# A change to a kernel

A Trainium2 kernel in raw Bass. Each change is traced through the code before it is run; then its result is given, and at the end why.

## The inputs

From the reference program:

~~~python
D_MODEL = 1024
BATCH = 1
SEQ = 512
DEPTH = 1
CHUNK = 64
MEM_LEN = 256
MIX_DIM = D_MODEL
GLA_HEADS = 4
GLA_DV = MIX_DIM // 2 // GLA_HEADS
GLA_DK = GLA_DV // 2
GLA_GATE_RANK = 16
GLA_TAU = 16.0
SB_HEADS = 8
SB_HD = MIX_DIM // 2 // SB_HEADS
SB_BLOCK = 128
MEM_HEADS = 4
MEM_HD = D_MODEL // MEM_HEADS
N_EXPERTS = 32
TOP_K = 4
D_EXPERT = D_MODEL
SWIGLU_LIMIT = 7.0
SWIGLU_ALPHA = 1.702
EXPERT_BLOCK = 128
EPS = 1e-5
Q_G = GLA_HEADS * GLA_DK
V_G = GLA_HEADS * GLA_DV
SB_W = SB_HEADS * SB_HD
IN_SPLITS = (Q_G, Q_G, V_G, GLA_GATE_RANK, V_G, SB_W, SB_W, SB_W)
IN_DIM = sum(IN_SPLITS)
IN_OFFSETS = tuple(int(v) for v in np.cumsum(IN_SPLITS)[:-1])
kernel_name = "hybrid_gla_stickbreak_moe_block"
_drawn_inputs = setup_inputs
def setup_inputs(seed: int = 0) -> dict:
    key = jax.random.key(seed)
    ks = jax.random.split(key, 24)
    def nrm(k, shape, scale):
        return jax.random.normal(k, shape, jnp.float32) * scale
    def gain(k, shape):
        return 1.0 + 0.05 * jax.random.normal(k, shape, jnp.float32)
    L = DEPTH
    return {
        'x': nrm(ks[0], (BATCH, SEQ, D_MODEL), 1.0),
        'mem': nrm(ks[1], (BATCH, MEM_LEN, D_MODEL), 1.0),
        'g_mix': gain(ks[2], (L, D_MODEL)),
        'w_in': nrm(ks[3], (L, D_MODEL, IN_DIM), D_MODEL ** -0.5),
        'w_gla_gate': nrm(ks[4], (L, GLA_GATE_RANK, Q_G), GLA_GATE_RANK ** -0.5),
        'b_gla_gate': nrm(ks[5], (L, Q_G), 0.5),
        'g_gla_head': gain(ks[6], (L, GLA_DV)),
        'w_out': nrm(ks[7], (L, MIX_DIM, D_MODEL), MIX_DIM ** -0.5),
        'g_mem_q': gain(ks[8], (L, D_MODEL)),
        'g_mem_kv': gain(ks[9], (L, D_MODEL)),
        'w_mq': nrm(ks[10], (L, D_MODEL, MEM_HEADS * MEM_HD), D_MODEL ** -0.5),
        'w_mk': nrm(ks[11], (L, D_MODEL, MEM_HEADS * MEM_HD), D_MODEL ** -0.5),
        'w_mv': nrm(ks[12], (L, D_MODEL, MEM_HEADS * MEM_HD), D_MODEL ** -0.5),
        'w_mo': nrm(ks[13], (L, MEM_HEADS * MEM_HD, D_MODEL), (MEM_HEADS * MEM_HD) ** -0.5),
        'g_ffn': gain(ks[14], (L, D_MODEL)),
        'w_router': nrm(ks[15], (L, D_MODEL, N_EXPERTS), D_MODEL ** -0.5),
        'b_router': nrm(ks[16], (L, N_EXPERTS), 0.01),
        'w_gu': nrm(ks[17], (L, N_EXPERTS, D_MODEL, 2 * D_EXPERT), D_MODEL ** -0.5),
        'b_gu': nrm(ks[18], (L, N_EXPERTS, 2 * D_EXPERT), 0.02),
        'w_down': nrm(ks[19], (L, N_EXPERTS, D_EXPERT, D_MODEL), D_EXPERT ** -0.5),
        'b_down': nrm(ks[20], (L, N_EXPERTS, D_MODEL), 0.02),
        'g_final': gain(ks[21], (D_MODEL,)),
    }
def setup_inputs(seed=0):
    import zlib
    import numpy as np
    out = dict(_drawn_inputs(seed))
    spreads = {}
    factors = {'b_gu': 5.846, 'b_down': 6.682}
    for name, (base, spread) in spreads.items():
        noise = np.random.default_rng([zlib.crc32(name.encode()), seed]).standard_normal(out[name].shape)
        drawn = base * np.exp(spread * noise) if base else spread * noise
        out[name] = __import__('jax').numpy.asarray(drawn.astype(out[name].dtype))
    for name, factor in factors.items():
        out[name] = (out[name] * factor).astype(out[name].dtype)
    return out
~~~

## The kernel

This version passes the check below. Parts that the changes do not touch are left out, as marked.

~~~python
from contextlib import ExitStack
import numpy as np
import concourse.bass as bass
from concourse import mybir
F32 = mybir.dt.float32
F32R = mybir.dt.float32r
I32 = mybir.dt.int32
U32 = mybir.dt.uint32
ALU = mybir.AluOpType
ACT = mybir.ActivationFunctionType
AX = mybir.AxisListType
P = 128
T = 512
TT = T // P
D = 1024
KT = D // P
# ... lines 17 to 24 left out
E = 32
K = 4
C = 96
OVER = T // C
MAX_ITEMS = E + T * K // C
COLS = MAX_ITEMS + 1
PADS = C
LIMIT = 7.0
ALPHA = 1.702
QG, KG, VG, GLR, RG, QS, KS, VS = 0, 256, 512, 1024, 1040, 1552, 2064, 2576
class Banks:
    def __init__(self):
        self.names, self.bank, self.taker, self.before = [], {}, {}, {}
        self.last, self.next = {}, 0
    def add(self, name, taker, pool=tuple(range(8))):
        b = pool[self.next % len(pool)]
        self.next += 1
        self.before[name] = self.last.get(b)
        self.last[b] = name
# ... lines 44 to 87 left out
        for half in range(2):
# ... lines 89 to 103 left out
        for half in range(2):
# ... lines 105 to 112 left out
        for half in range(2):
# ... lines 114 to 119 left out
def build(nc, x, mem, g_mix, w_in, w_gla_gate, b_gla_gate, g_gla_head, w_out, g_mem_q, g_mem_kv,
# ... lines 121 to 124 left out
    with ExitStack() as ctx:
        def sb(name, shape, dt=F32):
            return ctx.enter_context(nc.sbuf_tensor(name, shape, dt))
        def sem(name):
            return ctx.enter_context(nc.semaphore(name))
        ring = sb("ring", [P, 6, 4096])
        scratch = ring[:, 4:6, :].rearrange("p a b -> p (a b)")
        x_at = nc.sbuf_base
# ... lines 133 to 135 left out
        h_at = nc.sbuf_base
        H = sb("H", [P, KT, T])
        mix_at = nc.sbuf_base
        MIX = sb("MIX", [P, KT, T])
        v_at = nc.sbuf_base
# ... lines 141 to 145 left out
        q_at = nc.sbuf_base
        QGb = sb("QGb", [P, 1024])
        KDb = sb("KDb", [P, 1024])
# ... lines 149 to 151 left out
        ident = sb("ident", [P, P])
# ... lines 153 to 155 left out
        before = sb("before", [P, P])
# ... lines 157 to 160 left out
        bguT = sb("bguT", [P, 16, E])
        gcols = sb("gcols", [P, 4 * KT + 1])
# ... lines 163 to 221 left out
        n_items_f = VSb[:, 672:673]
# ... lines 223 to 231 left out
        slot_gate = KDb[0:C, 0:COLS]
        acc_f = KDb[0:C, COLS:2 * COLS]
        acc_row = KDb[0:C, 108:108 + COLS].bitcast(I32)
# ... lines 235 to 240 stand in the diff
        bias_cur = KDb[:, 296:312]
        src_f = KDb[0:C, 320:320 + COLS]
        iota_c = KDb[:, 400:400 + C]
        x_rows = H[0:C, 0:2, :].rearrange("p a b -> p (a b)")
        y_rows = H[0:C, 2:4, :].rearrange("p a b -> p (a b)")
        g_fin = H[:, 4:6, :].rearrange("p a b -> p (a b)")
        fl = MIX[:, :, :].rearrange("p a b -> p (a b)")
# ... lines 248 to 258 stand in the diff
        w_glr_lo = nc.alloc_sbuf_tensor_at("w_glr_lo", [P, KT, 16], F32R, offset=glr_at)
# ... lines 260 to 269 stand in the diff
        s_const = sem("constants_built")
        s_x = [sem(f"x_tile_loaded_{i}") for i in range(TT)]
        s_gain = sem("gain_rows_loaded")
# ... lines 273 to 281 left out
        s_w = [sem(f"ring_slot_loaded_{s}") for s in range(6)]
# ... lines 283 to 311 left out
        s_rowsout = sem("rows_stored")
# ... lines 313 to 317 left out
        s_gatee = sem("gates_by_expert_ready")
        s_onehot = sem("tile_pick_onehots_ready")
        s_items = sem("items_ready")
# ... lines 321 to 339 stand in the diff
        s_out = sem("output_stored")
        class Chain:
            def __init__(self, engine, semaphore):
                self.engine, self.sem, self.n = engine, semaphore, 0
            def inc(self, ins):
                self.n += 1
                ins.then_inc(self.sem, 1)
            def wait(self):
                self.engine.wait_ge(self.sem, self.n)
            def link(self, ins):
                self.inc(ins)
                self.wait()
        def wait_filled(eng, name):
            eng.wait_ge(s_full, plan.filled(name))
# ... lines 354 to 357 left out
        def slot(s):
            return ring[:, s, :].rearrange("p (k c) -> p k c", k=KT)
        LOADS = [
# ... lines 361 to 369 left out
        LOADED = [sum(s == l[0] for l in LOADS) for s in range(6)]
        SLOT_FREED = {0: ("y2", 3, 1), 1: ("y2", 3, 1), 2: ("y2", 3, 0), 3: ("y2", 3, 0),
                      4: ("oc", 3, 1), 5: ("oc", 3, 1)}
        SPLITS = {
# ... lines 374 to 384 left out
        def chunk_part(name, lo):
            return ring_r[:, SPLITS[name][0 if lo else 2], :].rearrange("p (k c) -> p k c", k=KT)
        HI_ORDER = ([("hT", k) for k in range(KT)] + [("glr",), ("mix", 4), ("mix", 5), ("mix", 6)]
                    + [("gT", f) for f in range(4)] + [("mix", 7)]
                    + [("mT", k) for k in range(KT)] + [("h2T", k) for k in range(KT)]
                    + [("oc", h, dt) for h in range(MEM_HEADS) for dt in range(2)])
        def hi_count(name):
# ... lines 392 to 413 stand in the diff
            for i in range(TT):
                sp.dma_start(X[:, i, :], x[0, i * P:(i + 1) * P, :]).then_inc(s_x[i], 16)
            for n, (s, src, after) in enumerate(LOADS):
                if n == X_AGAIN:
                    for i in range(TT):
                        wait_filled(sp, ("rg", 3))
                        sp.dma_start(X[:, i, :], x[0, i * P:(i + 1) * P, :]).then_inc(s_x[i], 16)
                if after is not None:
                    wait_filled(sp, after)
                sp.dma_start(slot(s), src).then_inc(s_w[s], 16)
# ... lines 424 to 443 stand in the diff
            for i in range(TT):
                sp.wait_ge(s_fout, i + 1)
                sp.dma_start(out[0, i * P:(i + 1) * P, :], xn[:, i, :]).then_inc(s_out, 16)
            sp.wait_ge(s_out, 16 * TT)
        @block.tensor
        def _(pe):
            mm = nc.tensor.matmul
# ... lines 451 to 472 left out
                def transpose(k, i):
                    return nc.tensor.transpose(bank((stage, k))[:, i * P:(i + 1) * P],
                                               src[:, i, k * P:(k + 1) * P], ident[:, :])
# ... lines 476 to 588 left out
            def sb_seg(h, i, skip=0):
                bk, col, _ = SB_SEG[i]
# ... lines 591 to 599 left out
            def sb_suffix(h):
                pe.wait_ge(s_sbspm, h + 1)
                sp_ = sb_sp[h % 2]
                for i in range(TT):
                    for i2 in range(i, TT):
                        o = SB_SEG[i2][2]
                        last = mm(sb_seg(h, i, i2 - i), lhsT=(neg_tri if i2 == i else neg_ones)[:, :],
                                  rhs=sp_[:, o:o + T - i2 * P], start=False, stop=True,
                                  skip_group_check=True)
# ... lines 609 to 748 left out
            for i in range(TT):
                for half in range(2):
# ... lines 751 to 759 left out
                    b = begin(("bd", i, half))
                    done(mm(b, lhsT=gate_eT[i * E:(i + 1) * E, :],
# ... lines 762 to 810 stand in the diff
            go = nc.scalar.activation
            nc.scalar.preload_act_table_set("natural_log_exp_and_others")
            for n, g in enumerate((g_mix, g_mem_q, g_mem_kv, g_ffn)):
# ... lines 814 to 824 left out
            def norm_rows(base, col):
                for i in range(TT):
# ... lines 827 to 829 left out
                    go(xn[:, i, :], X[:, i, :], ACT.Copy,
                       scale=rstd[:, col + i:col + i + 1]).then_inc(s_xn, 1)
# ... lines 832 to 845 left out
            def split_hi(name, u):
                s, nth, _, used = SPLITS[name]
# ... lines 848 to 1002 left out
            for k in range(KT):
                wait_filled(act, ("mT", k // 2))
                go(mT_hi[:, k, :], bank(("mT", k // 2))[:, (k % 2) * 256:(k % 2) * 256 + 256], ACT.Copy,
                   scale=gcols[:, 2 * KT + k:2 * KT + k + 1]).then_inc(s_ahi, 1)
# ... lines 1007 to 1031 left out
            for i in range(TT):
                for hp in range(2):
                    act.wait_ge(s_smax, 2 * i + hp + 1)
                    b = bank(("sc", i, hp))
                    for u in range(2):
                        h = 2 * hp + u
                        c = 4 * i + h
                        ins = go(probs[:, i, h, :], b[:, u * 256:(u + 1) * 256], ACT.Exp,
                                 bias=neg_max[:, c:c + 1], accum_out=row_sum[:, c:c + 1])
# ... lines 1041 to 1047 left out
            for h in range(MEM_HEADS):
                for dt in range(2):
                    wait_filled(act, ("oc", h, dt))
                    go(H_hi[:, 2 * h + dt, :], bank(("oc", h, dt)), ACT.Copy).then_inc(s_ahi, 1)
# ... lines 1052 to 1055 left out
            for k in range(1, KT, 2):
                scaled_by_gain(("h3T", k), H[:, k, :], 3, k)
            act.wait_ge(s_negv, 1)
            for i in range(TT):
                ins = go(gate4[:, i, :], top_v[:, i, 0:K], ACT.Exp, bias=neg_v0[:, i:i + 1],
                         accum_out=gsum[:, i:i + 1])
# ... lines 1062 to 1102 stand in the diff
                power_half(rstd[:, i:i + 1], ssq[:, i:i + 1], D).then_inc(s_fss, 1)
        @block.vector
        def _(dve):
# ... lines 1106 to 1119 left out
            for i in range(TT):
# ... lines 1121 to 1123 left out
                if i == 2:
                    wait_filled(dve, ("gcols",))
                    took(("gcols",), v.tensor_copy(gcols[:, 0:4 * KT], bank(("gcols",))[:, 0:4 * KT]))
# ... lines 1127 to 1170 left out
            def gla_gate(tp):
                dve.wait_ge(s_ogr, tp + 1)
                dve.wait_ge(s_rgd, 2 * tp + 2)
                for i in (2 * tp, 2 * tp + 1):
                    for h in range(4):
                        c = 16 + 4 * i + h
                        ins = v.scalar_tensor_tensor(og[:, i, h, :], og[:, i, h, :], rstd[:, c:c + 1],
# ... lines 1178 to 1181 left out
            def fill(g):
                if plan.taker[g] != "dve":
                    if g == ("gs", 1):
                        for j in range(2):
                            wait_emptied(dve, ("gs", j))
                        for i in range(2):
                            ins = v.tensor_tensor(kd[:, 2 * i:2 * i + 2, :], kd[:, 2 * i:2 * i + 2, :],
# ... lines 1189 to 1415 left out
            for i in range(TT):
# ... lines 1417 to 1426 left out
                v.tensor_tensor(pick_rhs[:, tile, 1, :], in_item[:, tile, :],
                                over(gate4[:, i, :], COLS), ALU.mult).then_inc(s_onehot, 1)
            ch.inc(v.tensor_copy(item_e[:, 0:E], iota_e))
            no = MAX_ITEMS - E
            ch.link(v.tensor_tensor(over_m[:, 0:no, :], over_upto.unsqueeze(1).broadcast_to([P, no, E]),
                                    iota_o[:, 0:no].unsqueeze(2).broadcast_to([P, no, E]), ALU.is_le))
# ... lines 1433 to 1439 stand in the diff
            ch.link(v.tensor_copy(slot_gate, b[:, COLS:2 * COLS]))
            ch.inc(v.tensor_copy(acc_row, acc_f))
            ch.link(v.tensor_scalar_min(src_f, acc_f, float(T - 1)))
            ch.link(v.tensor_copy(src_row, src_f))
            dve.sem_inc(s_items, 1)
            for i in range(TT):
                for half in range(2):
                    wait_filled(dve, ("bd", i, half))
                    o = half * 512
                    took(("bd", i, half), v.tensor_tensor(X[:, i, o:o + 512], X[:, i, o:o + 512],
# ... lines 1450 to 1512 stand in the diff
                v.scalar_tensor_tensor(xn[:, i, :], X[:, i, :], rstd[:, i:i + 1], g_fin, ALU.mult,
                                       ALU.mult).then_inc(s_fout, 1)
        @block.gpsimd
        def _(pool):
# ... lines 1517 to 1519 left out
            pool.sem_inc(s_eps, 1)
# ... lines 1521 to 1568 left out
            pool.sem_inc(s_const, 1)
            pool.wait_ge(s_items, 1)
            n = pool.value_load(n_items_i[0:1, 0:1], min_val=E, max_val=MAX_ITEMS)
            def gather(t):
                if isinstance(t, int) and t == 0:
                    ch.link(g.tensor_copy(gather_idx, src_row[:, 0:1]))
                else:
                    pool.wait_ge(s_xt, t)
                    g.tensor_copy(gather_idx, src_row[:, bass.ds(t, 1)]).then_inc(s_gidx, 1)
                pool.wait_ge(s_rowsout, 16 * TT)
                if not (isinstance(t, int) and t == 0):
                    pool.wait_ge(s_gidx, t)
# ... lines 1581 to 1602 stand in the diff
        "w_down", "b_down", "g_final"]
def kernel(**inputs):
# ... lines 1605 to 1616 left out
~~~

## The check

Each version is built for the chip and then run in the instruction-level simulator with its race detector on. The run must end, and the outputs must be finite and agree with the reference within bounds. A version can fail by a data race, a semaphore race, a deadlock, NaN or inf, wrong values, a read of memory that it has not written, or a refusal by the build. The simulator fills memory that was never written with NaN and refuses most reads of bytes that still belong to an earlier tile. The race detector takes semaphore waits and drains, with what follows from them, as order. Queue order serves between TensorE's matmuls and transposes, except in the row-tile case below; on another engine it does not order a compute instruction's write after an earlier compute instruction's read, whatever the distance. It also counts as data races, when nothing orders them, two engines on one PSUM bank and 32-partition quadrant, reads included; two matmuls from different row tiles of one tiling mode into one bank and quadrant; and two Pool instructions in which different Q7 cores both read or both write the same 16 partitions, the cores being counted from each operand's start partition. A wait on an engine's compute instruction covers its earlier compute instructions. Most reads of SBUF or PSUM bytes last written under another tensor's name are refused, padding included.

## Change 1, to the kernel above

~~~diff
--- before.py
+++ after.py
@@ -235,6 +235,8 @@
         src_row = KDb[0:C, 164:164 + COLS].bitcast(I32)
         item_expert = KDb[:, 220:220 + 64].bitcast(I32)
         n_items_i = KDb[:, 284:285].bitcast(I32)
+        last_item_i = KDb[:, 285:286].bitcast(I32)
+        late_item_i = KDb[:, 289:290].bitcast(I32)
         gather_idx = KDb[0:C, 286:287].bitcast(I32)
         scatter_idx = KDb[0:C, 287:288].bitcast(I32)
         gate_cur = KDb[0:C, 288:289]
@@ -248,11 +250,12 @@
         pick_rhs = fl[:, 0:32 * COLS].rearrange("p (n two m) -> p n two m", n=16, two=2)
         in_item = fl[:, 32 * COLS:48 * COLS].rearrange("p (n m) -> p n m", n=16)
         in_slot = STb[:, 512:512 + 16 * C].rearrange("p (n c) -> p n c", n=16)
-        xsT = fl[:, 0:768].rearrange("p (k c) -> p k c", k=KT)
-        act_f = fl[:, 768:1152].rearrange("p (k c) -> p k c", k=4)
-        gate_h = fl[:, 1536:1920].rearrange("p (k c) -> p k c", k=4)
-        lin_h = fl[:, 1920:2304].rearrange("p (k c) -> p k c", k=4)
-        sig_h = fl[:, 2304:2688].rearrange("p (k c) -> p k c", k=4)
+        gate_h = fl[:, 0:384].rearrange("p (k c) -> p k c", k=4)
+        sig_h = fl[:, 384:768].rearrange("p (k c) -> p k c", k=4)
+        lin_h = fl[:, 768:1536].rearrange("p (k c) -> p k c", k=KT)
+        xs_next = fl[:, 1536:2304].rearrange("p (k c) -> p k c", k=KT)
+        xsT = fl[:, 2304:3072].rearrange("p (k c) -> p k c", k=KT)
+        lin_rows = H[0:C, 6:8, :].rearrange("p a b -> p (a b)")
         ring_r = nc.alloc_sbuf_tensor_at("ring_split", [P, 6, 4096], F32R, offset=ring_at)
         H_hi = nc.alloc_sbuf_tensor_at("H_hi", [P, KT, T], F32R, offset=h_at)
         H_lo = nc.alloc_sbuf_tensor_at("H_lo", [P, KT, T], F32R, offset=x_at)
@@ -260,10 +263,12 @@
         MIX_lo = nc.alloc_sbuf_tensor_at("MIX_lo", [P, KT, T], F32R, offset=mix_at)
         mT_hi = nc.alloc_sbuf_tensor_at("mT_hi", [P, KT, M], F32R, offset=vg_at)
         mT_lo = nc.alloc_sbuf_tensor_at("mT_lo", [P, KT, M], F32R, offset=q_at)
-        wd_hi = nc.alloc_sbuf_tensor_at("wd_hi", [P, KT, D], F32R, offset=x_at)
-        wd_lo = nc.alloc_sbuf_tensor_at("wd_lo", [P, KT, D], F32R, offset=v_at)
-        act_hi = nc.alloc_sbuf_tensor_at("act_hi", [P, KT, C], F32R, offset=h_at + 3 * D * 4)
-        act_lo = nc.alloc_sbuf_tensor_at("act_lo", [P, KT, C], F32R, offset=q_at)
+        w_hi = [nc.alloc_sbuf_tensor_at("w_hi_a", [P, 2, 2, D], F32R, offset=x_at + 4096 * 4),
+                nc.alloc_sbuf_tensor_at("w_hi_x", [P, 2, 2, D], F32R, offset=x_at)]
+        act_hi = nc.alloc_sbuf_tensor_at("act_hi", [P, KT, C], F32R, offset=v_at)
+        act_lo = nc.alloc_sbuf_tensor_at("act_lo", [P, KT, C], F32R, offset=v_at + 768 * 4)
+        xs_hi = nc.alloc_sbuf_tensor_at("xs_hi", [P, KT, C], F32R, offset=v_at + 1536 * 4)
+        xs_lo = nc.alloc_sbuf_tensor_at("xs_lo", [P, KT, C], F32R, offset=v_at + 2304 * 4)
         psum = ctx.enter_context(nc.psum_tensor("psum", [P, 8, 512], F32))
         def bank(name):
             return psum[:, plan.bank[name], :]
@@ -321,19 +326,32 @@
         s_gidx = sem("gather_index_ready")
         s_xrow = sem("item_rows_gathered")
         s_xt = sem("item_rows_transposed")
-        s_xs = sem("item_xT_ready")
-        s_gu = sem("item_gu_bank_filled")
-        s_gut = sem("item_gu_half_taken")
-        s_gmin = sem("item_gate_clamped")
-        s_sig = sem("item_exp_ready")
-        s_actT = sem("item_act_half_ready")
-        s_whi = sem("item_down_hi_ready")
-        s_wlo = sem("item_down_lo_ready")
-        s_y = sem("item_y_filled")
+        s_m = [sem(f"item_chunk_loaded_{j}") for j in range(12)]
+        s_lhi = sem("lin_chunk_hi_ready")
+        s_llo = sem("lin_chunk_lo_ready")
+        s_lused = sem("lin_chunk_multiplied")
+        s_gused = sem("gate_chunk_multiplied")
+        s_dhi = sem("down_chunk_hi_ready")
+        s_dlo = sem("down_chunk_lo_ready")
+        s_dused = sem("down_chunk_multiplied")
+        s_g0 = sem("gate_first_half_filled")
+        s_gmin = sem("gate_half_clamped")
+        s_sig = sem("gate_half_sigmoid_ready")
+        s_linrow = sem("lin_rows_ready")
+        s_lt = sem("lin_rows_transposed")
+        s_ltt = sem("lin_transposes_taken")
+        s_actf = sem("act_half_ready")
+        s_acthi = sem("act_half_hi_ready")
+        s_actlo = sem("act_half_lo_ready")
+        s_xnext = sem("next_xT_ready")
+        s_xhi = sem("xT_hi_ready")
+        s_xlo = sem("xT_lo_ready")
+        s_xs = sem("xT_in_place")
         s_gcur = sem("item_gate_column_ready")
         s_yrow = sem("item_y_rows_ready")
         s_sidx = sem("scatter_index_ready")
         s_scat = sem("item_rows_added")
+        s_yfree = sem("item_y_rows_scattered")
         s_mstep = sem("item_dve_step")
         s_fss = sem("final_square_sum_ready")
         s_fout = sem("final_rows_ready")
@@ -392,22 +410,24 @@
             return HI_ORDER.index(name) + 1
         def wait_slot(eng, s, nth):
             eng.wait_ge(s_w[s], 16 * nth)
-        ITEM = [(0, "gate0"), (1, "lin0"), (4, "gate1"), (5, "lin1"), (2, "down0"), (3, "down1")]
-        def chunk_source(e, what):
-            if what == "gate0":
-                return w_gu[0, e, :, 0:512].rearrange("(k p) c -> p k c", p=P)
-            if what == "gate1":
-                return w_gu[0, e, :, 512:1024].rearrange("(k p) c -> p k c", p=P)
-            if what == "lin0":
-                return w_gu[0, e, :, 1024:1536].rearrange("(k p) c -> p k c", p=P)
-            if what == "lin1":
-                return w_gu[0, e, :, 1536:2048].rearrange("(k p) c -> p k c", p=P)
-            h = 0 if what == "down0" else 512
-            return w_down[0, e, h:h + 512, :].rearrange("(k p) c -> p k c", p=P)
-        def chunk_place(s, what):
-            if what.startswith("down"):
-                return ring[:, s, :].rearrange("p (k c) -> p k c", k=4)
-            return slot(s)
+        def ring_half(tile, j):
+            return tile[:, j // 2, (j % 2) * 2048:(j % 2) * 2048 + 2048].rearrange("p (k c) -> p k c", k=2)
+        def lin_w(c):
+            return ring_half(ring, 8 + c)
+        def lin_lo(c):
+            return ring_half(ring_r, 8 + c)
+        def gate_w(c):
+            return ring_half(ring, 4 + c)
+        def down_w(c):
+            return ring_half(ring, c)
+        def down_lo(c):
+            return ring_half(ring_r, c)
+        def chunk_hi(c):
+            return w_hi[c // 2][:, c % 2, :, :]
+        def gu_rows(e, c, a):
+            return w_gu[0, e, 256 * c:256 * c + 256, a:a + D].rearrange("(k p) c -> p k c", p=P)
+        def down_rows(e, c):
+            return w_down[0, e, 256 * c:256 * c + 256, :].rearrange("(k p) c -> p k c", p=P)
         block = ctx.enter_context(nc.Block())
         @block.sync
         def _(sp):
@@ -424,20 +444,45 @@
             for i in range(TT):
                 sp.wait_ge(s_xn, 2 * TT + i + 1)
                 sp.dma_start(rows_dram[i * P:(i + 1) * P, :], xn[:, i, :]).then_inc(s_rowsout, 16)
-            for s, what in ITEM:
-                wait_filled(sp, SLOT_FREED[s])
-                sp.dma_start(chunk_place(s, what), chunk_source(0, what)).then_inc(s_w[s], 16)
+            def load_lin(e, c):
+                sp.dma_start(lin_w(c), gu_rows(e, c, D)).then_inc(s_m[8 + c], 16)
+            def load_gate(e, c):
+                sp.dma_start(gate_w(c), gu_rows(e, c, 0)).then_inc(s_m[4 + c], 16)
+            def load_down(e, c):
+                sp.dma_start(down_w(c), down_rows(e, c)).then_inc(s_m[c], 16)
+            for c in range(4):
+                wait_filled(sp, SLOT_FREED[4 + c // 2])
+                load_lin(0, c)
+            for c in range(4):
+                wait_filled(sp, SLOT_FREED[2 + c // 2])
+                load_gate(0, c)
+            for c in range(4):
+                wait_filled(sp, SLOT_FREED[c // 2])
+                load_down(0, c)
             sp.wait_ge(s_items, 1)
             n = sp.value_load(n_items_i[0:1, 0:1], min_val=E, max_val=MAX_ITEMS)
-            with sp.Fori(1, n) as t:
+            m = sp.value_load(last_item_i[0:1, 0:1], min_val=E - 1, max_val=MAX_ITEMS - 1)
+            for c in range(4):
+                sp.wait_ge(s_lused, c + 1)
+                load_lin(1, c)
+            for c in range(4):
+                sp.wait_ge(s_gused, c + 1)
+                load_gate(1, c)
+            with sp.Fori(2, n) as t:
                 e = sp.value_load(item_expert[0:1, bass.ds(t, 1)], min_val=0, max_val=E - 1)
-                for j, (s, what) in enumerate(ITEM):
-                    if j < 4:
-                        sp.wait_ge(s_gu, 4 * t - 3 + j)
-                    else:
-                        sp.wait_ge(s_whi, 4 * t - 4 + 2 * (j - 3))
-                        sp.wait_ge(s_wlo, 4 * t - 4 + 2 * (j - 3))
-                    sp.dma_start(chunk_place(s, what), chunk_source(e, what)).then_inc(s_w[s], 16)
+                d = sp.value_load(item_expert[0:1, bass.ds(t - 1, 1)], min_val=0, max_val=E - 1)
+                for c in range(4):
+                    sp.wait_ge(s_lused, 4 * t - 3 + c)
+                    load_lin(e, c)
+                for c in range(4):
+                    sp.wait_ge(s_gused, 4 * t - 3 + c)
+                    load_gate(e, c)
+                    sp.wait_ge(s_dused, 4 * t - 3 + c)
+                    load_down(d, c)
+            d = sp.value_load(item_expert[0:1, bass.ds(m, 1)], min_val=0, max_val=E - 1)
+            for c in range(4):
+                sp.wait_ge(s_dused, 4 * m + c + 1)
+                load_down(d, c)
             sp.wait_ge(s_scat, 16 * n)
             for i in range(TT):
                 sp.dma_start(X[:, i, :], acc_dram[i * P:(i + 1) * P, :]).then_inc(s_x[i], 16)
@@ -762,49 +807,95 @@
                             rhs=bdown[i * E:(i + 1) * E, half * 512:(half + 1) * 512],
                             start=True, stop=True))
             wait_emptied(pe, ("bd", 3, 1))
+            G0, G1, L0, T0, Y0 = 0, 1, 2, 4, 6
+            TERMS = ((0, 0), (0, 1), (1, 0))
             def item_transpose(t):
-                pe.wait_ge(s_xrow, 16 * (t + 1))
+                pe.wait_ge(s_xrow, 16 * t + 16)
                 for k in range(KT):
-                    last = nc.tensor.transpose(psum[:, 4 + k // 4, (k % 4) * C:(k % 4 + 1) * C],
+                    last = nc.tensor.transpose(psum[:, T0 + k // 4, (k % 4) * C:(k % 4 + 1) * C],
                                                x_rows[:, k * P:(k + 1) * P], ident[0:C, 0:C])
                 last.then_inc(s_xt, 1)
-            def item_up(t):
-                first = isinstance(t, int)
-                pe.wait_ge(s_xs, t + 1)
-                for j, (s, _) in enumerate(ITEM[:4]):
-                    pe.wait_ge(s_w[s], 16 * (LOADED[s] + 1 + t))
-                    if not first:
-                        pe.wait_ge(s_gut, 2 * t - 1 + j // 2)
-                    for f in range(4):
-                        for k in range(KT):
-                            last = mm(psum[:, j, f * C:(f + 1) * C], lhsT=slot(s)[:, k, f * P:(f + 1) * P],
-                                      rhs=xsT[:, k, :], start=k == 0, stop=k == KT - 1)
-                    last.then_inc(s_gu, 1)
-            def item_down(t, first=False):
-                if not first:
-                    pe.wait_ge(s_yrow, t)
-                for fk in range(KT):
-                    if fk % 4 == 0:
-                        pe.wait_ge(s_actT, 2 * t + 1 + fk // 4)
-                    if fk % 2 == 0:
-                        pe.wait_ge(s_whi, 4 * t + fk // 2 + 1)
-                        pe.wait_ge(s_wlo, 4 * t + fk // 2 + 1)
-                    for n, (a, w) in enumerate(((act_hi, wd_hi), (act_hi, wd_lo), (act_lo, wd_hi))):
-                        for half in range(2):
-                            last = mm(psum[0:C, 6 + half, :], lhsT=a[:, fk, :],
-                                      rhs=w[:, fk, half * 512:(half + 1) * 512],
-                                      start=fk == 0 and n == 0, stop=fk == KT - 1 and n == 2)
-                last.then_inc(s_y, 1)
+            def lin_transpose(t):
+                pe.wait_ge(s_linrow, t + 1)
+                pe.wait_ge(s_xnext, t + 1)
+                for f in range(KT):
+                    last = nc.tensor.transpose(psum[:, T0 + f // 4, (f % 4) * C:(f % 4 + 1) * C],
+                                               lin_rows[:, f * P:(f + 1) * P], ident[0:C, 0:C])
+                last.then_inc(s_lt, 1)
+            def gate_block(dst, k, f, q):
+                return mm(psum[:, dst, q * C:(q + 1) * C], lhsT=gate_w(k // 2)[:, k % 2, f * P:(f + 1) * P],
+                          rhs=xsT[:, k, :], start=k == 0 and q == 0, stop=k == KT - 1,
+                          skip_group_check=True)
+            def lin_and_gate(t):
+                pe.wait_ge(s_xlo, t + 1)
+                if not isinstance(t, int) or t > 0:
+                    pe.wait_ge(s_linrow, t)
+                    pe.wait_ge(s_gmin, 2 * t - 1)
+                for c in range(4):
+                    pe.wait_ge(s_llo, 4 * t + c + 1)
+                    for pos in range(12):
+                        k2, n, half = pos // 6, pos // 2 % 3, pos % 2
+                        k = 2 * c + k2
+                        a, b = TERMS[n]
+                        rows_ = (xs_lo if a else xs_hi)[:, k, :]
+                        cols_ = (lin_lo(c) if b else chunk_hi(c))[:, k2, half * 512:half * 512 + 512]
+                        x_last = mm(psum[0:C, L0 + half, :], lhsT=rows_, rhs=cols_, start=k == 0 and n == 0,
+                                    stop=k == KT - 1 and n == 2, skip_group_check=True)
+                        if pos == 0:
+                            if c == 0:
+                                pe.wait_ge(s_xs, t + 1)
+                            pe.wait_ge(s_m[4 + c], 16 * t + 16)
+                        if pos < 8:
+                            w_last = gate_block(G0, 2 * c + pos // 4, pos % 4, pos % 4)
+                    x_last.then_inc(s_lused, 1)
+                w_last.then_inc(s_g0, 1)
+            def down_chunk(v, c, gate):
+                pe.wait_ge(s_dlo, 4 * v + c + 1)
+                if c % 2 == 0:
+                    pe.wait_ge(s_actlo, 2 * v + c // 2 + 1)
+                for pos in range(12):
+                    k2, n, half = pos // 6, pos // 2 % 3, pos % 2
+                    f = 2 * c + k2
+                    a, b = TERMS[n]
+                    rows_ = (act_lo if a else act_hi)[:, f, :]
+                    cols_ = (down_lo(c) if b else chunk_hi(c))[:, k2, half * 512:half * 512 + 512]
+                    x_last = mm(psum[0:C, Y0 + half, :], lhsT=rows_, rhs=cols_, start=f == 0 and n == 0,
+                                stop=f == KT - 1 and n == 2, skip_group_check=True)
+                    if gate and pos < 8:
+                        w_last = gate_block(G1, 2 * c + pos // 4, 4 + pos % 4, pos % 4)
+                        if pos == 7:
+                            w_last.then_inc(s_gused, 1)
+                x_last.then_inc(s_dused, 1)
+            def down_and_gate(t, transpose_next=True):
+                pe.wait_ge(s_gmin, 2 * t)
+                pe.wait_ge(s_yrow, t)
+                for c in range(4):
+                    down_chunk(t, c, True)
+                    if c == 0:
+                        lin_transpose(t)
+                    if c == 1 and transpose_next:
+                        pe.wait_ge(s_ltt, t + 1)
+                        item_transpose(t + 1)
             pe.wait_ge(s_items, 1)
-            n = pe.value_load(n_items_i[0:1, 0:1], min_val=E, max_val=MAX_ITEMS)
+            m = pe.value_load(last_item_i[0:1, 0:1], min_val=E - 1, max_val=MAX_ITEMS - 1)
+            pe.sem_inc(s_dused, 4)
             item_transpose(0)
-            item_up(0)
+            lin_and_gate(0)
+            for c in range(4):
+                for q in range(8):
+                    last = gate_block(G1, 2 * c + q // 4, 4 + q % 4, q % 4)
+                last.then_inc(s_gused, 1)
+            lin_transpose(0)
+            pe.wait_ge(s_ltt, 1)
             item_transpose(1)
-            item_down(0, first=True)
-            with pe.Fori(1, n) as t:
-                item_up(t)
-                item_transpose(t + 1)
-                item_down(t)
+            lin_and_gate(1)
+            with pe.Fori(1, m) as t:
+                down_and_gate(t)
+                lin_and_gate(t + 1)
+            down_and_gate(m, transpose_next=False)
+            pe.wait_ge(s_yrow, m + 1)
+            for c in range(4):
+                down_chunk(m + 1, c, False)
         @block.scalar
         def _(act):
             ch = Chain(act, s_act)
@@ -1062,41 +1153,104 @@
                 if i < TT - 1:
                     ch.inc(ins)
             ins.then_inc(s_gexp, 1)
+            act.wait_ge(s_rowsout, 16 * TT)
+            for c in range(2):
+                act.wait_ge(s_m[8 + c], 16)
+                go(chunk_hi(c), lin_w(c), ACT.Copy).then_inc(s_lhi, 1)
             for i in range(TT):
                 act.wait_ge(s_x2b, i + 1)
                 act.dma_start(acc_dram[i * P:(i + 1) * P, :], X[:, i, :]).then_inc(s_accinit, 16)
             act.dma_start(g_fin, g_final.rearrange("(a d) -> a d", a=1).broadcast_to([P, D]))\
                 .then_inc(s_gfin, 16)
-            def item(t):
-                first = isinstance(t, int)
-                for half in range(2):
-                    if not first and half == 0:
-                        act.wait_ge(s_y, t)
-                    s = ITEM[4 + half][0]
-                    act.wait_ge(s_w[s], 16 * (LOADED[s] + 1 + t))
-                    for u in range(2):
-                        go(wd_hi[:, 4 * half + 2 * u:4 * half + 2 * u + 2, :],
-                           chunk_place(s, "down")[:, 2 * u:2 * u + 2, :], ACT.Copy).then_inc(s_whi, 1)
-                    act.wait_ge(s_gmin, 2 * t + 1 + half)
-                    if not (first and half == 0):
-                        act.wait_ge(s_actT, 2 * t + half)
-                    go(sig_h, gate_h, ACT.Exp, scale=-ALPHA).then_inc(s_sig, 1)
-                if not first:
-                    act.wait_ge(s_yrow, t)
-                go(gate_cur, slot_gate[:, bass.ds(t, 1)], ACT.Copy).then_inc(s_gcur, 1)
-                act.wait_ge(s_gcur, t + 1)
-                act.wait_ge(s_y, t + 1)
-                if not first:
-                    act.wait_ge(s_scat, 16 * t)
+            def lin_hi(t, c):
+                act.wait_ge(s_m[8 + c], 16 * t + 16)
+                if not isinstance(t, int) or t > 0:
+                    act.wait_ge(s_dused, 4 * t + c - 3)
+                go(chunk_hi(c), lin_w(c), ACT.Copy).then_inc(s_lhi, 1)
+            def down_hi(v, c, last=False):
+                act.wait_ge(s_m[c], 16 * v)
+                if last:
+                    act.wait_ge(s_dused, 4 * v + c - 3)
+                else:
+                    act.wait_ge(s_lused, 4 * v + c + 1)
+                go(chunk_hi(c), down_w(c), ACT.Copy).then_inc(s_dhi, 1)
+            def lin_out(t):
+                act.wait_ge(s_lused, 4 * t + 4)
+                if not isinstance(t, int) or t > 0:
+                    act.wait_ge(s_lt, t)
+                go(lin_rows.rearrange("p (a b) -> p a b", a=2), psum[0:C, 2:4, :], ACT.Copy)\
+                    .then_inc(s_linrow, 1)
+            def sigmoid(t, half):
+                act.wait_ge(s_gmin, 2 * t + half + 1)
+                go(sig_h, gate_h, ACT.Sigmoid, scale=ALPHA).then_inc(s_sig, 1)
+            def xT_hi(t):
+                act.wait_ge(s_xnext, t + 1)
+                if not isinstance(t, int) or t > 0:
+                    act.wait_ge(s_lused, 4 * t)
+                go(xs_hi[:, :, :], xs_next, ACT.Copy).then_inc(s_xhi, 1)
+            def a_hi(t, half):
+                act.wait_ge(s_actf, 2 * t + half + 1)
+                act.wait_ge(s_dused, 4 * t + 2 * half + 2)
+                go(act_hi[:, 4 * half:4 * half + 4, :], gate_h, ACT.Copy).then_inc(s_acthi, 1)
+            def y_out(v):
+                go(gate_cur, slot_gate[:, bass.ds(v - 1, 1)], ACT.Copy).then_inc(s_gcur, 1)
+                act.wait_ge(s_gcur, v)
+                act.wait_ge(s_dused, 4 * v + 4)
+                act.wait_ge(s_yfree, v)
                 go(y_rows.rearrange("p (a b) -> p a b", a=2), psum[0:C, 6:8, :], ACT.Copy,
                    scale=gate_cur).then_inc(s_yrow, 1)
-            act.wait_ge(s_rowsout, 16 * TT)
+            act.sem_inc(s_dhi, 4)
+            act.sem_inc(s_acthi, 2)
+            act.sem_inc(s_yrow, 1)
             act.wait_ge(s_accinit, 16 * TT)
             act.wait_ge(s_items, 1)
-            n = act.value_load(n_items_i[0:1, 0:1], min_val=E, max_val=MAX_ITEMS)
-            item(0)
-            with act.Fori(1, n) as t:
-                item(t)
+            m = act.value_load(last_item_i[0:1, 0:1], min_val=E - 1, max_val=MAX_ITEMS - 1)
+            nc.scalar.preload_act_table_set("sigmoid_and_others")
+            xT_hi(0)
+            lin_hi(0, 2)
+            lin_hi(0, 3)
+            lin_out(0)
+            sigmoid(0, 0)
+            xT_hi(1)
+            lin_hi(1, 0)
+            a_hi(0, 0)
+            lin_hi(1, 1)
+            lin_hi(1, 2)
+            sigmoid(0, 1)
+            lin_hi(1, 3)
+            down_hi(1, 0)
+            a_hi(0, 1)
+            down_hi(1, 1)
+            with act.Fori(1, m) as t:
+                lin_out(t)
+                down_hi(t, 2)
+                sigmoid(t, 0)
+                down_hi(t, 3)
+                xT_hi(t + 1)
+                lin_hi(t + 1, 0)
+                a_hi(t, 0)
+                lin_hi(t + 1, 1)
+                lin_hi(t + 1, 2)
+                sigmoid(t, 1)
+                lin_hi(t + 1, 3)
+                y_out(t)
+                down_hi(t + 1, 0)
+                a_hi(t, 1)
+                down_hi(t + 1, 1)
+            lin_out(m)
+            down_hi(m, 2)
+            sigmoid(m, 0)
+            down_hi(m, 3)
+            down_hi(m + 1, 0, last=True)
+            a_hi(m, 0)
+            down_hi(m + 1, 1, last=True)
+            down_hi(m + 1, 2, last=True)
+            y_out(m)
+            sigmoid(m, 1)
+            a_hi(m, 1)
+            down_hi(m + 1, 3, last=True)
+            y_out(m + 1)
+            nc.scalar.preload_act_table_set("natural_log_exp_and_others")
             for i in range(TT):
                 act.wait_ge(s_x[i], 48)
                 ch.link(go(xn[:, i, :], X[:, i, :], ACT.Square, accum_out=ssq[:, i:i + 1]))
@@ -1433,7 +1587,11 @@
             ch.link(v.reduce_sum(item_e[:, E:E + no], over_m[:, 0:no, :], AX.X))
             ch.link(v.tensor_single_scalar(n_items_f, over_upto[:, E - 1:E], float(E), ALU.add))
             ch.inc(v.tensor_copy(item_expert[:, 0:MAX_ITEMS], item_e[:, 0:MAX_ITEMS]))
-            ch.link(v.tensor_copy(n_items_i, n_items_f))
+            ch.inc(v.tensor_copy(n_items_i, n_items_f))
+            ch.link(v.tensor_scalar_add(n_items_f, n_items_f, -1.0))
+            ch.link(v.tensor_copy(last_item_i, n_items_f))
+            ch.link(v.tensor_scalar_add(n_items_f, n_items_f, -2.0))
+            ch.link(v.tensor_copy(late_item_i, n_items_f))
             wait_filled(dve, ("table",))
             b = bank(("table",))[0:C, :]
             ch.inc(v.tensor_scalar(acc_f, b[:, 0:COLS], pad_row[0:C, :], None, ALU.add))
@@ -1450,63 +1608,147 @@
                                                           bank(("bd", i, half)), ALU.add))
                 dve.wait_ge(s_dve_took, n_took[0])
                 dve.sem_inc(s_x2b, 1)
-            PER_ITEM = 16
-            def item(t):
-                first = isinstance(t, int)
-                steps = [0]
-                def link(ins):
-                    steps[0] += 1
+            STEPS = 12
+            class Steps:
+                def __init__(self, t):
+                    self.t, self.n = t, 0
+                def link(self, ins):
+                    self.n += 1
                     ins.then_inc(s_mstep, 1)
-                    dve.wait_ge(s_mstep, PER_ITEM * t + steps[0])
-                e = 0 if first else dve.value_load(item_expert[0:1, bass.ds(t, 1)], min_val=0, max_val=E - 1)
+                    dve.wait_ge(s_mstep, STEPS * self.t + self.n)
+                def finish(self):
+                    assert self.n <= STEPS
+                    if self.n < STEPS:
+                        dve.sem_inc(s_mstep, STEPS - self.n)
+            def lin_lo_part(t, c):
+                dve.wait_ge(s_lhi, 4 * t + c + 1)
+                v.tensor_tensor(lin_lo(c), lin_w(c), chunk_hi(c).bitcast(F32), ALU.subtract)\
+                    .then_inc(s_llo, 1)
+            def down_lo_part(w, c):
+                dve.wait_ge(s_dhi, 4 * w + c + 1)
+                v.tensor_tensor(down_lo(c), down_w(c), chunk_hi(c).bitcast(F32), ALU.subtract)\
+                    .then_inc(s_dlo, 1)
+            def t_bank(u):
+                return psum[:, 4 + u, 0:4 * C].rearrange("p (k c) -> p k c", k=4)
+            def over_c(a):
+                return a.unsqueeze(2).broadcast_to([P, 4, C])
+            def xT_next(t):
                 dve.wait_ge(s_xt, t + 1)
-                gb = gcols[:, 3 * KT:4 * KT]
+                if not isinstance(t, int) or t > 0:
+                    dve.wait_ge(s_xhi, t)
+                    dve.wait_ge(s_xs, t)
                 for u in range(2):
-                    ins = v.tensor_tensor(xsT[:, 4 * u:4 * u + 4, :],
-                                          psum[:, 4 + u, 0:4 * C].rearrange("p (k c) -> p k c", k=4),
-                                          gb[:, 4 * u:4 * u + 4].unsqueeze(2).broadcast_to([P, 4, C]),
-                                          ALU.mult)
-                    if u == 0:
-                        steps[0] += 1
-                        ins.then_inc(s_mstep, 1)
-                ins.then_inc(s_xs, 1)
-                link(v.tensor_copy(bias_cur, bguT[:, :, bass.ds(e, 1)].rearrange("p f o -> p (f o)")))
-                for half in range(2):
-                    gbank = psum[:, 2 * half, 0:4 * C].rearrange("p (k c) -> p k c", k=4)
-                    lbank = psum[:, 2 * half + 1, 0:4 * C].rearrange("p (k c) -> p k c", k=4)
-                    bg = bias_cur[:, 4 * half:4 * half + 4].unsqueeze(2).broadcast_to([P, 4, C])
-                    bl = bias_cur[:, 8 + 4 * half:12 + 4 * half].unsqueeze(2).broadcast_to([P, 4, C])
-                    s = ITEM[4 + half][0]
-                    for u in range(2):
-                        dve.wait_ge(s_whi, 4 * t + 2 * half + u + 1)
-                        k = 4 * half + 2 * u
-                        v.tensor_tensor(wd_lo[:, k:k + 2, :], chunk_place(s, "down")[:, 2 * u:2 * u + 2, :],
-                                        wd_hi[:, k:k + 2, :].bitcast(F32), ALU.subtract)\
-                            .then_inc(s_wlo, 1)
-                    dve.wait_ge(s_gu, 4 * t + 2 * half + 1)
-                    link(v.tensor_tensor(gate_h, gbank, bg, ALU.add))
-                    v.tensor_scalar_min(gate_h, gate_h, LIMIT).then_inc(s_gmin, 1)
-                    dve.wait_ge(s_sig, 2 * t + half + 1)
-                    link(v.tensor_scalar_add(sig_h, sig_h, 1.0))
-                    link(v.reciprocal(sig_h, sig_h))
-                    link(v.tensor_tensor(gate_h, gate_h, sig_h, ALU.mult))
-                    dve.wait_ge(s_gu, 4 * t + 2 * half + 2)
-                    v.tensor_tensor(lin_h, lbank, bl, ALU.add).then_inc(s_gut, 1)
-                    dve.wait_ge(s_gut, 2 * t + half + 1)
-                    link(v.tensor_scalar(lin_h, lin_h, LIMIT, -LIMIT, ALU.min, ALU.max))
-                    hi, lo = (a[:, 4 * half:4 * half + 4, :] for a in (act_hi, act_lo))
-                    link(v.scalar_tensor_tensor(act_f, lin_h, 1.0, gate_h, ALU.add, ALU.mult))
-                    link(v.tensor_copy(hi, act_f))
-                    v.tensor_tensor(lo, act_f, hi.bitcast(F32), ALU.subtract).then_inc(s_actT, 1)
-                    dve.wait_ge(s_actT, 2 * t + half + 1)
-                assert steps[0] <= PER_ITEM
-                while steps[0] < PER_ITEM:
-                    steps[0] += 1
-                    dve.sem_inc(s_mstep, 1)
-            n = dve.value_load(n_items_i[0:1, 0:1], min_val=E, max_val=MAX_ITEMS)
-            item(0)
-            with dve.Fori(1, n) as t:
-                item(t)
+                    ins = v.tensor_tensor(xs_next[:, 4 * u:4 * u + 4, :], t_bank(u),
+                                          over_c(gcols[:, 3 * KT + 4 * u:3 * KT + 4 * u + 4]), ALU.mult)
+                ins.then_inc(s_xnext, 1)
+            def xT_lo(t):
+                dve.wait_ge(s_xhi, t + 1)
+                v.tensor_tensor(xs_lo[:, :, :], xs_next, xs_hi[:, :, :].bitcast(F32), ALU.subtract)\
+                    .then_inc(s_xlo, 1)
+            def xT_place(t):
+                if not isinstance(t, int) or t > 0:
+                    dve.wait_ge(s_gused, 4 * t)
+                v.tensor_copy(xsT, xs_next).then_inc(s_xs, 1)
+            def bias(st, t):
+                if not isinstance(t, int):
+                    dve.wait_ge(s_gmin, 2 * t)
+                e = t if isinstance(t, int) else dve.value_load(item_expert[0:1, bass.ds(t, 1)], min_val=0,
+                                                                max_val=E - 1)
+                st.link(v.tensor_copy(bias_cur, bguT[:, :, bass.ds(e, 1)].rearrange("p f o -> p (f o)")))
+            def gate_in(st, t, half):
+                if half == 0:
+                    dve.wait_ge(s_g0, t + 1)
+                else:
+                    dve.wait_ge(s_gused, 4 * t + 4)
+                dve.wait_ge(s_actlo, 2 * t + half + 2)
+                st.link(v.tensor_tensor(gate_h, psum[:, half, 0:4 * C].rearrange("p (k c) -> p k c", k=4),
+                                        over_c(bias_cur[:, 4 * half:4 * half + 4]), ALU.add))
+                v.tensor_scalar_min(gate_h, gate_h, LIMIT).then_inc(s_gmin, 1)
+            def lin_in(st, t):
+                dve.wait_ge(s_lt, t + 1)
+                if not isinstance(t, int):
+                    dve.wait_ge(s_actf, 2 * t)
+                for u in range(2):
+                    ins = v.tensor_tensor(lin_h[:, 4 * u:4 * u + 4, :], t_bank(u),
+                                          over_c(bias_cur[:, 8 + 4 * u:12 + 4 * u]), ALU.add)
+                ins.then_inc(s_ltt, 1)
+                dve.wait_ge(s_ltt, t + 1)
+                st.link(v.tensor_scalar(lin_h, lin_h, LIMIT, -LIMIT, ALU.min, ALU.max))
+            def activate(st, t, half):
+                dve.wait_ge(s_sig, 2 * t + half + 1)
+                st.link(v.tensor_tensor(gate_h, gate_h, sig_h, ALU.mult))
+                v.scalar_tensor_tensor(gate_h, lin_h[:, 4 * half:4 * half + 4, :], 1.0, gate_h,
+                                       ALU.add, ALU.mult).then_inc(s_actf, 1)
+            def a_lo(t, half):
+                dve.wait_ge(s_acthi, 2 * t + half + 3)
+                hs = slice(4 * half, 4 * half + 4)
+                v.tensor_tensor(act_lo[:, hs, :], gate_h, act_hi[:, hs, :].bitcast(F32), ALU.subtract)\
+                    .then_inc(s_actlo, 1)
+            dve.sem_inc(s_dlo, 4)
+            dve.sem_inc(s_actlo, 2)
+            m = dve.value_load(last_item_i[0:1, 0:1], min_val=E - 1, max_val=MAX_ITEMS - 1)
+            lin_lo_part(0, 0)
+            xT_next(0)
+            xT_lo(0)
+            xT_place(0)
+            for c in range(1, 4):
+                lin_lo_part(0, c)
+            st = Steps(0)
+            bias(st, 0)
+            gate_in(st, 0, 0)
+            lin_in(st, 0)
+            activate(st, 0, 0)
+            xT_next(1)
+            lin_lo_part(1, 0)
+            xT_lo(1)
+            a_lo(0, 0)
+            xT_place(1)
+            lin_lo_part(1, 1)
+            lin_lo_part(1, 2)
+            gate_in(st, 0, 1)
+            lin_lo_part(1, 3)
+            activate(st, 0, 1)
+            down_lo_part(1, 0)
+            a_lo(0, 1)
+            down_lo_part(1, 1)
+            st.finish()
+            with dve.Fori(1, m) as t:
+                st = Steps(t)
+                bias(st, t)
+                gate_in(st, t, 0)
+                down_lo_part(t, 2)
+                lin_in(st, t)
+                activate(st, t, 0)
+                down_lo_part(t, 3)
+                xT_next(t + 1)
+                lin_lo_part(t + 1, 0)
+                xT_lo(t + 1)
+                a_lo(t, 0)
+                xT_place(t + 1)
+                lin_lo_part(t + 1, 1)
+                lin_lo_part(t + 1, 2)
+                gate_in(st, t, 1)
+                lin_lo_part(t + 1, 3)
+                activate(st, t, 1)
+                down_lo_part(t + 1, 0)
+                a_lo(t, 1)
+                down_lo_part(t + 1, 1)
+                st.finish()
+            st = Steps(m)
+            bias(st, m)
+            gate_in(st, m, 0)
+            down_lo_part(m, 2)
+            lin_in(st, m)
+            activate(st, m, 0)
+            down_lo_part(m, 3)
+            down_lo_part(m + 1, 0)
+            a_lo(m, 0)
+            down_lo_part(m + 1, 1)
+            down_lo_part(m + 1, 2)
+            gate_in(st, m, 1)
+            activate(st, m, 1)
+            a_lo(m, 1)
+            down_lo_part(m + 1, 3)
             dve.wait_ge(s_gfin, 16)
             for i in range(TT):
                 dve.wait_ge(s_fss, i + 1)
@@ -1581,22 +1823,28 @@
                 g.indirect_dma_start(out=x_rows, out_offset=None, in_=rows_dram[:, :],
                                      in_offset=bass.IndirectOffsetOnAxis(gather_idx, 0))\
                     .then_inc(s_xrow, 16)
-            def scatter(t):
-                if not (isinstance(t, int) and t == 0):
-                    pool.wait_ge(s_scat, 16 * t)
-                g.tensor_copy(scatter_idx, acc_row[:, bass.ds(t, 1)]).then_inc(s_sidx, 1)
+            def scatter(w):
+                if not isinstance(w, int):
+                    pool.wait_ge(s_scat, 16 * w - 16)
+                    pool.sem_inc(s_yfree, 1)
+                g.tensor_copy(scatter_idx, acc_row[:, bass.ds(w - 1, 1)]).then_inc(s_sidx, 1)
                 pool.wait_ge(s_accinit, 16 * TT)
-                pool.wait_ge(s_sidx, t + 1)
-                pool.wait_ge(s_yrow, t + 1)
+                pool.wait_ge(s_sidx, w)
+                pool.wait_ge(s_yrow, w + 1)
                 g.indirect_dma_start(out=acc_dram[:, :],
                                      out_offset=bass.IndirectOffsetOnAxis(scatter_idx, 0),
                                      in_=y_rows, in_offset=None, compute_op=ALU.add).then_inc(s_scat, 16)
-            gather(0)
-            gather(1)
-            scatter(0)
-            with pool.Fori(1, n) as t:
-                gather(t + 1)
-                scatter(t)
+            pool.sem_inc(s_yfree, 1)
+            for t in range(4):
+                gather(t)
+            scatter(1)
+            with pool.Fori(4, n) as t:
+                gather(t)
+                scatter(t - 2)
+            late = pool.value_load(late_item_i[0:1, 0:1], min_val=E - 3, max_val=MAX_ITEMS - 3)
+            scatter(late + 1)
+            scatter(late + 2)
+            scatter(late + 3)
             pool.wait_ge(s_scat, 16 * n)
 _INS = ["x", "mem", "g_mix", "w_in", "w_gla_gate", "b_gla_gate", "g_gla_head", "w_out", "g_mem_q",
         "g_mem_kv", "w_mq", "w_mk", "w_mv", "w_mo", "g_ffn", "w_router", "b_router", "w_gu", "b_gu",
~~~

### Trace

1. The diff, in order.
 - Views: `last_item_i` is KDb column 285 and `late_item_i` is column 289. `gate_h`, `sig_h`, `lin_h`, `xs_next` and `xsT` are re-cut inside `fl[:, 0:3072]`. `lin_rows` is H[0:C, 6:8].
 - Aliases: `w_hi` (two tensors, at x_at+16 KiB and x_at), and `act_hi`, `act_lo`, `xs_hi`, `xs_lo` at v_at.
 - Semaphores: `s_m[0..11]`, the `s_l*`, `s_d*` and `s_x*` families, and `s_yfree`.
 - SP: half-slot loads. Lin uses ring slots 4-5, gate 2-3, down 0-1.
 - PE: lin on banks 2,3; gate on 0,1; transposes on 4,5; down on 6,7, one item late.
 - ACT: chunk high parts, `Sigmoid`, `y_out`, and two table preloads.
 - DVE: `n_items_f` is decremented twice for the two new integers, and the item loop is re-ordered with STEPS = 12.
 - Pool: four gathers ahead, scatter lagging, and a three-scatter tail.

2. Column overlap. `item_expert` covers 220..283, `n_items_i` 284, last 285, gather 286, scatter 287, `gate_cur` 288, late 289, `bias_cur` 296..311. No two meet. Values: n, then n-1, then n-3. The load bounds (31..52 and 29..50, with MAX_ITEMS = 53) match.

3. SP counts. Load t of lin chunk c waits `s_lused` 4t-3+c, which is PE's chunk c of item t-1. Gate waits `s_gused` likewise; both G0 and G1 reads of that half slot precede it on PE. In trip t=2, down loads item 1 after `s_dused` 5+c. PE's initial 4 makes that chunk c of v=1. The tail loads item m after 4m+c+1, which is v=m. `down_hi(v, c)` waits `s_m[c]` at 16v, and exactly v loads have been issued.

4. Shared high buffers: can `lin_hi(1, 0)` overwrite `chunk_hi(0)` under lin(0)? Its `s_dused` wait of 1 is met by the preset 4. But ACT has passed `lin_out(0)`, whose `s_lused` wait of 4 covers all of lin(0). For t of 2 or more, 4t+c-3 is down(t-1, c). `down_hi(v, c)` waits `s_lused` 4v+c+1. Both directions are held.

5. PSUM. `gate_block` starts only at k=0, q=0. The Trainium skill's PSUM page says this clears the whole bank's bits in the written quadrants, so q=1..3 overwrite their own disjoint 96 columns first and accumulate afterwards. Readers: G0 is rewritten after `s_gmin` 2t-1, G1 after 2t, lin banks after `s_linrow` t, and Y banks after `s_yrow` t, where the preset of 1 plus t-1 outputs matches. Banks 4,5 alternate through `s_xnext` and `s_ltt`. No two engines share a bank unordered.

6. DVE and ACT temporaries. `gate_in` waits `s_actlo` 2t+half+2, the preceding `a_lo`. `xs_next` is rewritten after `s_xhi` t and `s_xs` t. `xsT` waits `s_gused` 4t. `bias_cur` waits `s_gmin` 2t. `lin_h` waits `s_actf` 2t. `act_hi` waits `s_dused` 4t+2half+2. All cover the earlier readers.

7. `gate_cur` in the tail: `y_out(m)` reads it and `y_out(m + 1)` writes it without a direct `s_yrow` wait. Between them `sigmoid(m, 1)` increments `s_sig`. DVE's `activate(m, 1)` waits on that, and ACT's `a_hi(m, 1)` waits `s_actf` 2m+2. A wait on the sigmoid covers the earlier ACT read, so the chain orders the pair.

8. Pool and cycles. `gather(3)` needs `s_xt` 3, from PE trip 1, which needs only the preset `s_yrow`. `scatter(1)` waits `s_yrow` 2, from ACT trip 1; its `s_yfree` preset of 1 suffices. `y_out(2)` needs `s_yfree` 2, raised on entry to `scatter(2)` after `gather(4)`, which needs `s_xt` 4 from `item_transpose(3)` in PE trip 2; that precedes any need of y_out(2). Last trip: t=n-1 gathers n-1 and scatters n-3; the tail gives n-2, n-1, n. PE transposes 0..m. No cycle appears.

9. Early ACT writes. `chunk_hi(0)` and `chunk_hi(1)` go to x_at+4096 words before `s_accinit`, guarded by `s_rowsout` 64. Lines 133 to 135 are left out, so which tensor lies there is not shown. `chunk_hi(2)` and `chunk_hi(3)` follow the accinit wait. `lin_rows` is written and read under H. `ring_r` low parts are written by DVE under that name before PE reads them.

10. The routing hunk. Before, `ch.link(v.tensor_copy(n_items_i, n_items_f))` waited. Now the lines are `ch.inc(v.tensor_copy(n_items_i, n_items_f))` followed at once by `ch.link(v.tensor_scalar_add(n_items_f, n_items_f, -1.0))`. `Chain.inc` only increments the semaphore; in these lines `Chain.wait` is reached only through `link`. Is the copy's read of VSb column 672 ordered before the add's write of the same column? The wait inside `link` comes after the add is issued. The preceding instruction, the `item_expert` copy, is also `inc`, and the last wait is after the `ALU.add` that produced `n_items_f`. That orders the value's creation before both, not the copy before the add.

11. Could the queue settle it? By the check's terms, queue order on a non-TensorE engine does not order a write after an earlier read, at any distance. The Trainium skill's VectorE page likewise calls the DRAIN a start-to-start gap and not a data-visibility fence. No other engine's wait stands between these two adjacent DVE instructions. The pair is unordered: a read and a write of VSb[:, 672:673].

12. The later neighbours are held: the add is linked before `last_item_i` is copied, that copy is linked before the -2.0 add, and that add is linked before `late_item_i`. Only the first read-then-write pair is open.

13. Weighing. The item pipeline's counts close, and the region in step 9 rests on unseen lines. The unordered pair of steps 10 and 11 lies on the straight-line path before the item loop, so it is met on every run and before any new loop trip. The values would likely come out right in queue order, so the forecast is a race report and not wrong numbers.

Verdict before the run: it fails with a data race (chance of passing: 5 in 100).

### Result

The version passed the check.

## Why change 1 passed

A near version was refused by the build:

~~~text
negative_wait: it waits on a semaphore against a negative constant, or a register that may be negative, for which a chip waits for ever: leave such a wait out: ['Pool_tmp_5618', 'Pool_tmp_5622', 'Pool_tmp_5635', 'Pool_tmp_5643', 'Pool_tmp_5662']
~~~

From that version to this one:

~~~diff
--- before.py
+++ after.py
@@ -237,4 +237,5 @@
         n_items_i = KDb[:, 284:285].bitcast(I32)
         last_item_i = KDb[:, 285:286].bitcast(I32)
+        late_item_i = KDb[:, 289:290].bitcast(I32)
         gather_idx = KDb[0:C, 286:287].bitcast(I32)
         scatter_idx = KDb[0:C, 287:288].bitcast(I32)
@@ -1590,4 +1591,6 @@
             ch.link(v.tensor_scalar_add(n_items_f, n_items_f, -1.0))
             ch.link(v.tensor_copy(last_item_i, n_items_f))
+            ch.link(v.tensor_scalar_add(n_items_f, n_items_f, -2.0))
+            ch.link(v.tensor_copy(late_item_i, n_items_f))
             wait_filled(dve, ("table",))
             b = bank(("table",))[0:C, :]
@@ -1839,7 +1842,8 @@
                 gather(t)
                 scatter(t - 2)
-            scatter(n - 2)
-            scatter(n - 1)
-            scatter(n)
+            late = pool.value_load(late_item_i[0:1, 0:1], min_val=E - 3, max_val=MAX_ITEMS - 3)
+            scatter(late + 1)
+            scatter(late + 2)
+            scatter(late + 3)
             pool.wait_ge(s_scat, 16 * n)
 _INS = ["x", "mem", "g_mix", "w_in", "w_gla_gate", "b_gla_gate", "g_gla_head", "w_out", "g_mem_q",
~~~

The Pool tail is the place that broke next door. Each `scatter(w)` waits on `16 * w - 16`, `w` and `w + 1`. The near version called `scatter(n - 2)`, `scatter(n - 1)` and `scatter(n)`, so its waits held 16n-48, n-2, n-1, 16n-32 and 16n-16. These are five distinct expressions with a subtraction, and the message names five Pool registers; the pairing is likely, since the registers are not tied to lines.

With the printed bound of at least 32 the smallest is 30, so the values are not negative in fact. The message speaks of a register that "may be negative". How the builder lost the bound is not printed.

This version loads n-3 as `late_item_i`. `scatter(late + 1)` then waits on 16·late, late+1 and late+2, and the later two calls only add more. No tail wait subtracts from a register. The value is right: `n_items_f` goes n, n-1, n-3. Column 289 is free, and both in-place adds and both copies are linked.

In the loop, `scatter(t - 2)` waits on 16t-48, which is 16 at the first trip, t=4. The presets of `s_yfree` and `s_yrow` keep the lagging pipeline moving, as step 8 counts.

The trace in hindsight. Steps 10, 11 and 13 carried the wrong forecast. They took `ch.inc(v.tensor_copy(n_items_i, n_items_f))` followed by `ch.link(v.tensor_scalar_add(n_items_f, n_items_f, -1.0))` as a nearly certain report. The code reading is right: no printed wait stands between that read and that write. The stated check says that queue order does not order such a pair, yet the run reported nothing. No printed message or rule explains it. Rating the report as nearly certain, because the pair is met on every run, was the assumption. The simulator's pass does not settle what a chip guarantees for the pair. Step 11 also leaned on the DRAIN warning, but the Trainium skill's VectorE page measures read-after-write there, not a write after a read.

Step 8 listed the tail as "n-2, n-1, n" and never checked the sign of its waits. `pool.wait_ge(s_scat, 16 * w - 16)` beside `scatter(late + 1)` would have shown why the third integer exists. The other counts recheck correctly.

To carry over. When a lagging stage is drained after a dynamic loop, write out each tail wait as register plus constant and check that the builder can see it is not negative. Off TensorE, a same-engine write after a read with only an increment between is unordered by the check's terms, though this run passed with one, an in-place add on the very column that the copy had read.
